# A change to a kernel

A Trainium2 kernel in raw Bass. Each change is traced through the code before it is run; then its result is given, and at the end why.

## The inputs

From the reference program:

~~~python
D_MODEL = 1024
BATCH = 1
SEQ = 256
DEPTH = 2
MIX_WIDTH = D_MODEL
GMLP_WIDTH = MIX_WIDTH // 2
N_GMLP_HEADS = 8
GMLP_HEAD_DIM = GMLP_WIDTH // N_GMLP_HEADS
CHUNK = 128
DIFF_WIDTH = MIX_WIDTH - GMLP_WIDTH
N_DIFF_HEADS = 4
DIFF_V_DIM = DIFF_WIDTH // N_DIFF_HEADS
DIFF_HEAD_DIM = DIFF_V_DIM // 2
BLOCK_Q = 128
IN_WIDTH = 2 * GMLP_WIDTH + 3 * DIFF_WIDTH
D_FF = ((8 * D_MODEL // 3 + 127) // 128) * 128
N_EXPERTS = 8
TOP_K = 2
D_FF_EXPERT = D_FF
N_DENSE = (DEPTH + 1) // 2
N_MOE = DEPTH // 2
N_MOD = 6
EPS = 1e-6
kernel_name = "hybrid_gmlp_diffattn_moe_adaln"
_drawn_inputs = setup_inputs
def setup_inputs(seed: int = 0) -> dict:
    key = jax.random.key(seed)
    ks = jax.random.split(key, 32)
    f32 = jnp.float32
    nrm = lambda k, shape, s: jax.random.normal(k, shape, f32) * s
    D = D_MODEL
    return {
        "x": nrm(ks[0], (BATCH, SEQ, D), 1.0),
        "c": nrm(ks[1], (BATCH, D), 1.0),
        "w_ada": nrm(ks[2], (DEPTH, D, N_MOD * D), 0.5 * D ** -0.5),
        "b_ada": nrm(ks[3], (DEPTH, N_MOD * D), 0.02),
        "norm1_g": 1.0 + nrm(ks[4], (DEPTH, D), 0.02),
        "norm2_g": 1.0 + nrm(ks[5], (DEPTH, D), 0.02),
        "w_in": nrm(ks[6], (DEPTH, D, IN_WIDTH), D ** -0.5),
        "w_out": nrm(ks[7], (DEPTH, MIX_WIDTH, D), MIX_WIDTH ** -0.5),
        "gmlp_vnorm_g": 1.0 + nrm(ks[8], (DEPTH, GMLP_WIDTH), 0.02),
        "gmlp_ws": nrm(ks[9], (DEPTH, N_GMLP_HEADS, CHUNK, CHUNK), CHUNK ** -0.5),
        "gmlp_bs": 1.0 + nrm(ks[10], (DEPTH, N_GMLP_HEADS, CHUNK), 0.1),
        "lam_q1": nrm(ks[11], (DEPTH, DIFF_HEAD_DIM), 0.1),
        "lam_k1": nrm(ks[12], (DEPTH, DIFF_HEAD_DIM), 0.1),
        "lam_q2": nrm(ks[13], (DEPTH, DIFF_HEAD_DIM), 0.1),
        "lam_k2": nrm(ks[14], (DEPTH, DIFF_HEAD_DIM), 0.1),
        "diff_subln_g": 1.0 + nrm(ks[15], (DEPTH, DIFF_V_DIM), 0.02),
        "ffn_w_gate": nrm(ks[16], (N_DENSE, D, D_FF), D ** -0.5),
        "ffn_w_up": nrm(ks[17], (N_DENSE, D, D_FF), D ** -0.5),
        "ffn_w_down": nrm(ks[18], (N_DENSE, D_FF, D), D_FF ** -0.5),
        "w_router": nrm(ks[19], (N_MOE, D, N_EXPERTS), D ** -0.5),
        "moe_w_gate": nrm(ks[20], (N_MOE, N_EXPERTS, D, D_FF_EXPERT), D ** -0.5),
        "moe_w_up": nrm(ks[21], (N_MOE, N_EXPERTS, D, D_FF_EXPERT), D ** -0.5),
        "moe_w_down": nrm(ks[22], (N_MOE, N_EXPERTS, D_FF_EXPERT, D), D_FF_EXPERT ** -0.5),
        "final_g": 1.0 + nrm(ks[23], (D,), 0.02),
    }
def setup_inputs(seed=0):
    import zlib
    import numpy as np
    out = dict(_drawn_inputs(seed))
    spreads = {}
    factors = {'norm1_g': 7.039,
     'norm2_g': 3.762,
     'gmlp_vnorm_g': 8.0,
     'lam_q1': 4.446,
     'lam_k1': 4.929,
     'lam_q2': 6.103,
     'lam_k2': 5.383,
     'diff_subln_g': 25.076,
     'final_g': 8.525}
    for name, (base, spread) in spreads.items():
        noise = np.random.default_rng([zlib.crc32(name.encode()), seed]).standard_normal(out[name].shape)
        drawn = base * np.exp(spread * noise) if base else spread * noise
        out[name] = __import__('jax').numpy.asarray(drawn.astype(out[name].dtype))
    for name, factor in factors.items():
        out[name] = (out[name] * factor).astype(out[name].dtype)
    return out
~~~

## The kernel

This version passes the check below. Parts that the changes do not touch are left out, as marked.

~~~python
import math
from contextlib import ExitStack
import numpy as np
import concourse.bass as bass
from concourse import mybir
from concourse.alu_op_type import AluOpType as ALU
ACT = mybir.ActivationFunctionType
AX = mybir.AxisListType
F32 = mybir.dt.float32
F32R = mybir.dt.float32r
I32 = mybir.dt.int32
U32 = mybir.dt.uint32
P = 128
D = 1024
KT = D // P
SEQ = 256
NT = SEQ // P
# ... lines 18 to 26 left out
NE = 8
FB = 256
NBLK = FF // FB
CB = 512
# ... lines 31 to 38 left out
SPLITS_PER_BLOCK = 6
SLOTS = 96
ROUNDS_MAX = -(-SEQ // SLOTS)
EXPERT_CHUNKS = 3 * NBLK
EXPERT_SPLITS = SPLITS_PER_BLOCK * NBLK
# ... lines 44 to 89 left out
def trunk(nc, t, out):
# ... lines 91 to 101 left out
    S_OUT = [0, 0]
    S_FFN = S_OUT[0] + 4 * (D // CB)
    S_IN[1] = S_FFN + EXPERT_SPLITS
    S_OUT[1] = S_IN[1] + 4 * (INW // CB)
    S_MOE = S_OUT[1] + 4 * (D // CB)
    assert EXPERT_SPLITS % NB_MOE == 0 and NB_MOE == 2 * NB
    def split_in_block(b, q):
        return 0 + q if b == 0 else 4 + (b - 1) * 6 + q
# ... lines 110 to 112 left out
    with ctx:
# ... lines 114 to 200 left out
        gate_of = sb("gate_of", [P, NT, ROUNDS_MAX * NE], offset=o); o += NT * ROUNDS_MAX * NE * 4
# ... lines 202 to 204 left out
        rows_of = sb("rows_of", [P, NT, ROUNDS_MAX * NE + 1, 2], offset=o); o += NT * (ROUNDS_MAX * NE + 1) * 8
# ... lines 206 to 222 left out
        before = sb("before", [P, P], offset=o + FB * 4)
# ... lines 224 to 229 left out
        slot_of = sb("slot_of", [P, NT, ROUNDS_MAX * NE + 1], offset=o); o += 224
# ... lines 231 to 236 left out
        w12 = sb("w12", [P, NT, 2], offset=o); o += 32
        wsum = sb("wsum", [P, NT, 1], offset=o); o += 32
        hit = sb("hit", [P, NT, 2, NE], offset=o); o += NT * 2 * NE * 4
        mask = sb("mask", [P, NT, NE], offset=o); o += 64
        most = sb("most", [P, ROUNDS_MAX], offset=o); o += 32
        rounds_f = sb("rounds_f", [P, ROUNDS_MAX], offset=o); o += 32
# ... lines 243 to 245 left out
        def hi_of(s):
            if s < S_MOE:
                return w_hi[:, s % NB, :]
            b = (s - S_MOE) % NB_MOE
            return more_hi[:, b, :] if b < NB else w_hi[:, (s - NB_MOE) % NB, :]
        def lo_of(s):
            if s < S_MOE:
                return w_lo[:, s % NB, :]
            b = (s - S_MOE) % NB_MOE
# ... lines 255 to 285 left out
        def sum_bank(i):
# ... lines 287 to 289 left out
            if layer == 0 and (layer, j) in BESIDE_IN[layer][:3]:
                return bank[(2 * BESIDE_IN[layer].index((layer, j)) + 1) % 3]
# ... lines 292 to 294 left out
        def sem(name):
            return ctx.enter_context(nc.semaphore(name))
# ... lines 297 to 299 left out
        split_used = sem("split_used")
# ... lines 301 to 333 left out
        g_gelu = sem("g_gelu")
        u_out = sem("u_out")
        ws_mm = sem("ws_mm")
        ws_out = sem("ws_out")
        qk_mm = sem("qk_mm")
        qk_out_a = sem("qk_out_a")
        qk_out_v = sem("qk_out_v")
        vstat_done = sem("vstat_done")
        vstd_done = sem("vstd_done")
        vrstd_done = sem("vrstd_done")
        v_done = sem("v_done")
        vm_mm = sem("vm_mm")
        ua_done = sem("ua_done")
        v_step = sem("v_step")
        v_step2 = sem("v_step2")
        sc_mm = sem("sc_mm")
        negmax = sem("negmax")
        exp_done = sem("exp_done")
        a_done = sem("a_done")
        at_mm = sem("at_mm")
        at_out = sem("at_out")
        o_mm = sem("o_mm")
        o_out = sem("o_out")
        lam_step = sem("lam_step")
        lam_dots = sem("lam_dots")
        lam_exps = sem("lam_exps")
        osq_done = sem("osq_done")
        ostd_done = sem("ostd_done")
        ob_done = sem("ob_done")
        ys_done = sem("ys_done")
        x_step = sem("x_step")
        x_own = sem("x_own")
        out_tile = sem("out_tile")
        down_end = sem("down_end")
        dve_step = sem("dve_step")
        act_step = sem("act_step")
        gu_mm = sem("gu_mm")
        silu_done = sem("silu_done")
        act_done = sem("act_done")
        fT_mm = sem("fT_mm")
        fT_hi_done = sem("fT_hi_done")
        fT_lo_done = sem("fT_lo_done")
        h_sent = sem("h_sent")
        logitT_mm = sem("logitT_mm")
        logitT_out = sem("logitT_out")
        idx_mm = sem("idx_mm")
# ... lines 380 to 385 stand in the diff
        row_now = sem("row_now")
        gather_on = sem("gather_on")
        store_on = sem("store_on")
        yg_in = [sem(f"yg_in{a}") for a in range(NT)]
        y_clear = sem("y_clear")
        first_half = sem("first_half")
        mix_done = sem("mix_done")
        last_pick = sem("last_pick")
        put_mm = sem("put_mm")
        put_done = sem("put_done")
        y_gated = sem("y_gated")
        back_mm = sem("back_mm")
        r_mm = sem("r_mm")
        r_out = sem("r_out")
        logit_mm = sem("logit_mm")
        gap_done = sem("gap_done")
        gexp_done = sem("gexp_done")
        mask_done = sem("mask_done")
        count_mm = sem("count_mm")
        total_mm = sem("total_mm")
        rows_hi_done = sem("rows_hi_done")
        rows_lo_done = sem("rows_lo_done")
        row_no_done = sem("row_no_done")
        pick_mm = sem("pick_mm")
        first_rows = sem("first_rows")
        rounds_done = sem("rounds_done")
        pick_done = sem("pick_done")
        ga_mm = sem("ga_mm")
        ga_hi = sem("ga_hi")
        ga_lo = sem("ga_lo")
        m_sl = sem("m_sl")
        m_ac = sem("m_ac")
        m_tm = sem("m_tm")
        m_th = sem("m_th")
        m_tl = sem("m_tl")
        out_ready = sem("out_ready")
        out_sent = [sem(f"out_sent{a}") for a in range(NT)]
        def kview(ap):
            return ap.rearrange("(k p) n -> p k n", p=P)
        def chunk_source(c):
            kind, layer, j, half = c
            if kind == "ada":
                return kview(t["w_ada"][layer])[:, 4 * half:4 * half + 4, CB * j:CB * j + CB]
            if kind == "in":
                return kview(t["w_in"][layer])[:, 4 * half:4 * half + 4, CB * j:CB * j + CB]
            if kind == "out":
                return kview(t["w_out"][layer])[:, 4 * half:4 * half + 4, CB * j:CB * j + CB]
# ... lines 433 to 485 left out
        def _(sp):
# ... lines 487 to 491 left out
            for n, c in enumerate(STREAM):
                if n >= RING:
# ... lines 494 to 498 left out
                    for past in STREAM[max(n - RING, 0):ahead - RING + 1]:
                        if past[0] == "ada" and (past[1], past[2]) in ADA[:4]:
                            sp.wait_ge(start_read, 2 * ADA.index((past[1], past[2])) + past[3] + 1)
# ... lines 502 to 507 left out
            def load_expert(e, turn):
                for j, (kind, b) in enumerate(EXPERT):
# ... lines 510 to 512 left out
                    sp.wait_ge(split_done, turn * EXPERT_SPLITS + freed(ahead - RING, past))
                    sp.sem_inc(sp_turn, 1)
# ... lines 515 to 521 left out
            n_turns = sp.value_load(rounds[0:1, 0:1], min_val=NE, max_val=ROUNDS_MAX * NE)
# ... lines 523 to 531 left out
        def _(pool):
# ... lines 533 to 554 left out
            def shift_h(i, dst, piece, quarters=(0, 2)):
                for n in quarters:
# ... lines 557 to 559 left out
                    pool.tensor_tensor(dst[:, a, cols], dst[:, a, cols], mod[:, piece, cols], ALU.add).then_inc(h_done, 1)
# ... lines 561 to 568 left out
            def v_squares(layer):
                for a in range(NT):
# ... lines 571 to 573 left out
                    pool.tensor_tensor(vsq[:, a, :], va, va, ALU.mult).then_inc(v_step, 1)
                pool.wait_ge(vgain_in, 16 * (layer + 1))
                pool.wait_ge(a_done, NH * (layer + 1))
                for a in range(NT):
                    pool.wait_ge(v_step, NT * layer + a + 1)
                    va = z[:, a, GW:2 * GW]
                    pool.tensor_tensor(va, va, vgain[:, :], ALU.mult).then_inc(v_step2, 1)
            pool.wait_ge(consts, 6)
            for i, name in enumerate(("lam_q1", "lam_k1", "lam_q2", "lam_k2")):
                broadcast(lam_rows[:, i, :, :], t[name].rearrange("l n -> (l n)"), lam_in)
            load_mixer(0)
            pool.dma_start(w_route[:, :, :], t["w_router"][0].rearrange("(k p) e -> p k e", p=P)).then_inc(route_in, 16)
            shift_h(0, h_tok, SH1)
            load_gain(1)
            load_vgain(0)
            v_squares(0)
            load_gain(2)
            pool.wait_ge(h_scaled, 5)
            load_mixer(1)
            load_gain(3)
            load_vgain(1)
            v_squares(1)
            for a in range(NT):
                for n in (a, 2 + a):
                    wait_quarter(pool, (h_done, h_own), 3, n)
                pool.dma_start(h_rows[P * a:P * a + P, :], m_htok[:, a, :]).then_inc(h_sent, 16)
            pool.memset(raw_before[:, :], 1.0).then_inc(pool_step, 1)
            pool.memset(y_sb[:, :], 0.0).then_inc(pool_step, 1)
            pool.iota(slot_int[:, :], pattern=[[1, P]], base=0, channel_multiplier=0).then_inc(pool_step, 1)
            pool.iota(tok_int[:, 0, :], pattern=[[P, NT]], base=0, channel_multiplier=1).then_inc(pool_step, 1)
            pool.iota(tok_int[:, 1, :], pattern=[[2 * P, NT]], base=-2 * SEQ, channel_multiplier=2).then_inc(pool_step, 1)
            pool.iota(tok_int[:, 2, :], pattern=[[0, NT]], base=2 * SEQ, channel_multiplier=1).then_inc(pool_step, 1)
            pool.wait_ge(pool_step, 11)
            pool.affine_select(out=before[:, :], in_=raw_before[:, :], compare_op=ALU.is_gt, fill=0.0,
                               base=0, pattern=[[1, P]], channel_multiplier=-1).then_inc(consts, 1)
            pool.tensor_copy(slot_no[:, :], slot_int[:, :]).then_inc(consts, 1)
            pool.tensor_copy(tok_row[:, :, :], tok_int[:, :, :]).then_inc(consts, 1)
            load_gain(4)
            def gather_tokens(turn):
                pool.wait_ge(idx_done, turn + 1)
                pool.sem_inc(gather_on, 1)
                pool.indirect_dma_start(out=hg[0:SLOTS, :], out_offset=None, in_=h_rows,
                                        in_offset=bass.IndirectOffsetOnAxis(ap=idx[0:SLOTS, 0:1], axis=0))\
                    .then_inc(hg_in, 16)
            def store_output(turn):
                pool.wait_ge(y_out, turn * 2 + 2)
                pool.wait_ge(row_now, turn + 1)
                pool.sem_inc(store_on, 1)
                pool.indirect_dma_start(out=y_rows, out_offset=bass.IndirectOffsetOnAxis(ap=idx[0:SLOTS, 2:3], axis=0),
                                        in_=y_sb[0:SLOTS, :], in_offset=None).then_inc(y_sent, 16)
            pool.dma_start(y_rows[0:2 * SEQ, :].rearrange("(p r) d -> p r d", r=4),
                           y_sb[:, :].unsqueeze(1).to_broadcast([P, 4, D])).then_inc(y_clear, 16)
            pool.wait_ge(h_sent, 16 * NT)
            pool.wait_ge(y_clear, 16)
# ... lines 628 to 633 stand in the diff
                pool.sem_inc(y_free, 1)
                pool.wait_ge(ga_mm, i * 2 + 2)
                gather_tokens(i + 1)
            store_output(n_last)
# ... lines 638 to 643 stand in the diff
        def _(act):
            steps = [0]
            def then(ins):
                steps[0] += 1
                ins.then_inc(act_step, 1)
                act.wait_ge(act_step, steps[0])
            def split_hi(s, src, like, base=0):
                buffers = NB if s < S_MOE else NB_MOE
                if s >= NB:
                    act.wait_ge(split_used, base + (s - buffers + 1))
                act.activation(like(hi_of(s)), src, ACT.Copy).then_inc(hi_done, 1)
            def flat(ap):
                return ap
            def pairs(ap):
                return ap.rearrange("p (g n) -> p g n", g=2)
            def wait_chunk(kind, n, base=0):
                slot, count = slot_count(kind, n)
                act.wait_ge(chunk_in[slot], base + count)
            def std_of_rows(i, junk):
                for n, (a, half) in enumerate(BY_TILE):
                    if i == 0:
                        act.wait_ge(x_in, 16)
                    else:
                        wait_quarter(act, (x_step, x_own), i - 1, n)
                    cols = slice(CB * half, CB * half + CB)
                    then(act.activation(junk[:, a, cols], x[:, a, cols], ACT.Square, accum_out=ssq[:, half, a:a + 1]))
                    if half == 0:
                        then(act.activation(mean0[:, a:a + 1], ssq[:, 0, a:a + 1], ACT.Identity,
                                            bias=eps_col[:, 0:1], scale=1.0 / D))
                    else:
                        act.activation(std[:, a:a + 1], ssq[:, 1, a:a + 1], ACT.Sqrt, bias=mean0[:, a:a + 1],
                                       scale=1.0 / D).then_inc(std_done, 1)
            def row_square(i, a, half):
                wait_rows(act, (x_step, x_own), i - 1, a, half)
                cols = slice(CB * half, CB * half + CB)
                then(act.activation(junk[:, :], x[:, a, cols], ACT.Square, accum_out=ssq[:, half, a:a + 1]))
                if half == 0:
                    then(act.activation(mean0[:, a:a + 1], ssq[:, 0, a:a + 1], ACT.Identity,
                                        bias=eps_col[:, 0:1], scale=1.0 / D))
                else:
                    act.activation(std[:, a:a + 1], ssq[:, 1, a:a + 1], ACT.Sqrt, bias=mean0[:, a:a + 1],
                                   scale=1.0 / D).then_inc(std_done, 1)
            def router_rows(a, half):
                act.wait_ge(r_mm, 2 * a + half + 1)
                act.activation(r_hT[:, 4 * half:4 * half + 4, P * a:P * a + P],
                               bank[2 * a + half][:, :].rearrange("p (k n) -> p k n", k=4), ACT.Copy).then_inc(r_out, 1)
# ... lines 690 to 744 left out
            def gu_hi(b, q):
# ... lines 746 to 748 left out
                split_hi(S_FFN + split_in_block(b, q), gu_raw(n, q), pairs)
            act.wait_ge(silu_c_done, 1)
            act.activation(silu_b[:, :, :, :], silu_c[:, :].rearrange("p (h k) -> p h k", h=2)[:, :, 0:2]
                           .unsqueeze(3).to_broadcast([P, 2, 2, P]), ACT.Copy).then_inc(silu_b_done, 1)
            act.wait_ge(consts, 5)
            for layer in range(DEPTH):
# ... lines 755 to 774 left out
                def block_done(t):
                    if layer == 0:
                        act.wait_ge(in0_used, 2 * (t + 1))
                    else:
                        act.wait_ge(split_used, S_IN[layer] + 4 * (t + 1))
# ... lines 780 to 912 left out
                if layer == 0:
                    for b in range(NBLK + 1):
# ... lines 915 to 942 left out
                        if b < NBLK:
                            for a in range(NT):
                                if a == 0:
                                    act.wait_ge(gu_mm, b + 1)
                                else:
                                    act.wait_ge(split_used, S_FFN + split_in_block(b, 3) + 1)
# ... lines 949 to 966 left out
            def expert_out(turn):
                act.wait_ge(y_free, turn + 1)
                act.wait_ge(split_used, turn * EXPERT_SPLITS + S_MOE)
                for half in range(2):
                    act.activation(y_sb[0:SLOTS, CB * half:CB * half + CB], bank[half][0:SLOTS, :], ACT.Copy)\
                       .then_inc(y_out, 1)
            then(act.activation(scratch[:, :], eps_col[:, :], ACT.Silu))
            modulation_out()
            def first_hi(i):
                ring = i * (16 * EXPERT_CHUNKS // RING)
                n = N0 + EWHERE[("gate", 0)]
                wait_chunk("gate", n, ring)
                wait_chunk("up", n + 1, ring)
                for q in range(NB):
                    split_hi(S_MOE + split_in_block(0, q), gu_raw(n, q), pairs, i * EXPERT_SPLITS)
            first_hi(0)
            act.wait_ge(pick_mm, 1)
            act.activation(hg[0:SLOTS, 0:CB], bank[2][0:SLOTS, :], ACT.Copy).then_inc(first_rows, 1)
            gathered_hi(0)
            act.wait_ge(rounds_done, 2)
            n_last = act.value_load(rounds[0:1, 1:2], min_val=NE - 1, max_val=ROUNDS_MAX * NE - 1)
            def turn(i, last):
                ring = i * (16 * EXPERT_CHUNKS // RING)
                splits = i * EXPERT_SPLITS
                blocks = i * NBLK
                def silu_of(b):
                    act.wait_ge(split_used, splits + (S_MOE + split_in_block(b, 3) + 1))
                    act.activation(m_silu[0:SLOTS, :], bank[4 + b % 2][0:SLOTS, 0:FB], ACT.Silu).then_inc(m_sl, 1)
                def hidden_hi(b):
                    act.wait_ge(m_tm, blocks + (b + 1))
                    act.activation((mT_hi, mT_hi_end)[b // (NBLK - 1)][:, :], bank[6][:, FB * (b % 2):FB * (b % 2) + 2 * SLOTS], ACT.Copy).then_inc(m_th, 1)
                def down_hi(b, parts=range(2)):
                    n = N0 + EWHERE[("down", b)]
                    wait_chunk("down", n, ring)
                    for c in parts:
                        split_hi(S_MOE + down_split(b, c), down_raw(n, c), flat, splits)
                for b in range(NBLK):
                    n = N0 + EWHERE[("gate", b)]
                    if b:
                        wait_chunk("gate", n, ring)
                        wait_chunk("up", n + 1, ring)
                    for q in range(4):
                        if b or q >= NB:
                            split_hi(S_MOE + split_in_block(b, q), gu_raw(n, q), pairs, splits)
                        if b and q == SILU_AFTER[b]:
                            silu_of(b - 1)
                        if b == 0 and q == 2:
                            expert_out(i)
# ... lines 1015 to 1022 stand in the diff
                            act.activation(y_pairs[a][:, 0, cols], y_pairs[a][:, 0, cols], ACT.Copy,
                                           scale=w12[:, a, 0:1]).then_inc(first_half, 1)
                    if b:
                        down_hi(b - 1)
                        hidden_hi(b - 1)
                silu_of(NBLK - 1)
                down_hi(NBLK - 1, [0])
                hidden_hi(NBLK - 1)
                down_hi(NBLK - 1, [1])
                if last:
                    then(act.activation(scratch[:, :], eps_col[:, :], ACT.Sqrt))
                else:
                    gathered_hi(i + 1)
                    first_hi(i + 1)
            with act.Fori(0, n_last) as i:
                turn(i, False)
            turn(n_last, True)
            std_of_rows(2 * DEPTH, h_tok)
        @blk.vector
        def _(dve):
            steps = [0]
            def then(ins):
                steps[0] += 1
                ins.then_inc(dve_step, 1)
                dve.wait_ge(dve_step, steps[0])
            def split_lo(s, count, src, like, splits=0):
                dve.wait_ge(hi_done, splits + (s + 1))
                dve.tensor_tensor(like(lo_of(s)), src, like(hi_of(s).bitcast(F32)),
                                  ALU.subtract).then_inc(split_done, 1)
            def flat(ap):
                return ap
            def pairs(ap):
                return ap.rearrange("p (g n) -> p g n", g=2)
            ada_no = [0]
            ada_seen = [0]
            def modulation_out(upto_block=None):
                upto_block = ada_no[0] if upto_block is None else upto_block
                for i in range(ada_seen[0], upto_block):
                    layer, j = ADA[i]
                    src = sum_bank(i)
                    if is_scale(i):
                        dve.wait_ge(ada_mm, i + 1)
                        norm_no = 2 * layer + (j // 2 == SC2)
                        if norm_no == 0:
                            dve.wait_ge(gain0_in, 16)
                        else:
                            dve.wait_ge(gain_in, 16 * norm_no)
                        half = j % 2
                        dve.scalar_tensor_tensor(out=mod_block(i), in0=src[:, :], scalar=1.0,
                                                 in1=gain[:, CB * half:CB * half + CB], op0=ALU.add,
                                                 op1=ALU.mult).then_inc(ada_out, 1)
                        dve.wait_ge(ada_out, i + 1)
                        dve.sem_inc(gain_used, 1)
# ... lines 1076 to 1079 left out
            def ada_half(half, tiles=range(4)):
# ... lines 1081 to 1090 left out
                for q in tiles:
                    k = 4 * half + q
                    first = half == 0 and q == start
                    ins = dve.scalar_tensor_tensor(
                        out=acc, in0=raw[:, n % RING, CB * q:CB * q + CB], scalar=silu_c[:, k:k + 1],
                        in1=ada_bias[:, i % 2, :] if first else acc, op0=ALU.mult, op1=ALU.add)
# ... lines 1097 to 1106 left out
            def norm(i, a_piece, b_piece, dst, quarters=range(4)):
                order = BY_HALF if a_piece is not None else BY_TILE
                for n in quarters:
# ... lines 1110 to 1115 left out
                    dve.scalar_tensor_tensor(out=dst[:, a, cols], in0=x[:, a, cols], scalar=rstd[:, a:a + 1],
                                             in1=by, op0=ALU.mult, op1=ALU.mult)\
                       .then_inc(out_ready if a_piece is None else h_scaled, 1)
                    if b_piece is not None and n % 2:
                        dve.wait_ge(h_scaled, 4 * i + n + 1)
                        dve.tensor_tensor(dst[:, a, cols], dst[:, a, cols], mod[:, b_piece, cols], ALU.add).then_inc(h_own, 1)
# ... lines 1122 to 1127 left out
            def row_scaled(i, n, a, half, piece, dst):
                cols = slice(CB * half, CB * half + CB)
                wait_rows(dve, (x_step, x_own), i - 1, a, half)
                dve.tensor_tensor(dst[:, a, cols], x[:, a, cols], mod[:, piece, cols], ALU.mult).then_inc(h_scaled, 1)
            def row_norm(i, n, a, half, piece, dst):
# ... lines 1133 to 1137 left out
                dve.scalar_tensor_tensor(out=dst[:, a, cols], in0=dst[:, a, cols], scalar=rstd[:, a:a + 1],
                                         in1=mod[:, piece, cols], op0=ALU.mult, op1=ALU.add)\
                   .then_inc((h_done, h_own)[a], 1)
            def row_update(stage, order, n, src, piece):
# ... lines 1142 to 1149 left out
                dve.tensor_tensor(ys[:, n % 2, :], src[:, :], mod[:, piece, cols], ALU.mult).then_inc(ys_done, 1)
                dve.wait_ge(ys_done, 4 * stage + n + 1)
                dve.tensor_tensor(x[:, a, cols], x[:, a, cols], ys[:, n % 2, :], ALU.add).then_inc((x_step, x_own)[a], 1)
# ... lines 1153 to 1174 left out
            def gu_lo(b, q):
                n = WHERE[("gate", 0, b, 0)]
                split_lo(S_FFN + split_in_block(b, q), taken(n, q), gu_raw(n, q), pairs)
# ... lines 1178 to 1189 left out
            for layer in range(DEPTH):
# ... lines 1191 to 1193 left out
                def block_done(t):
                    if layer == 0:
                        dve.wait_ge(in0_used, 2 * (t + 1))
                    else:
                        dve.wait_ge(split_used, S_IN[layer] + 4 * (t + 1))
# ... lines 1199 to 1203 left out
                def lambda_dots():
                    dve.wait_ge(lam_in, 64)
                    for i in range(2):
                        then(dve.tensor_tensor(lam_rows[:, 2 * i, :, :], lam_rows[:, 2 * i, :, :],
                                               lam_rows[:, 2 * i + 1, :, :], ALU.mult))
                        dve.tensor_reduce(lam_sum[:, i, :], lam_rows[:, 2 * i, :, :], axis=AX.X, op=ALU.add)\
                           .then_inc(lam_step, 1)
                    dve.wait_ge(lam_step, 2)
                    dve.sem_inc(lam_dots, 1)
                def lambdas():
                    dve.wait_ge(lam_exps, 1)
                    then(dve.tensor_tensor(lam[:, :], lam_exp[:, 0, :], lam_exp[:, 1, :], ALU.subtract))
                    for i in range(DEPTH):
                        then(dve.tensor_scalar(lam[:, i:i + 1], lam[:, i:i + 1], 0.8 - 0.6 * math.exp(-0.3 * i), None, ALU.add))
                def mixer_rows():
                    for g in range(2):
                        dve.wait_ge(ws_mm, 2 * layer + g + 1)
                        dve.tensor_tensor(wsT[:, 4 * g:4 * g + 4, :],
                                          bank[4 + g][:, :].rearrange("p (g n) -> p g n", g=4),
                                          upto[:, :].unsqueeze(1).to_broadcast([P, 4, P]), ALU.mult).then_inc(ws_out, 1)
                    dve.wait_ge(mixer_in, 48 * (layer + 1))
                    lam_init = 0.8 - 0.6 * math.exp(-0.3 * layer)
                    then(dve.tensor_scalar(subln[:, :], subln[:, :], 1.0 - lam_init, None, ALU.mult))
                def gate_sums():
                    for a in range(NT):
                        dve.wait_ge(v_step, NT * layer + a + 1)
                        dve.tensor_reduce(gstat[:, NG * a:NG * a + NG], vsq[:, a, :].rearrange("p (g n) -> p g n", g=NG),
                                          axis=AX.X, op=ALU.add).then_inc(vstat_done, 1)
                def head_max(h):
# ... lines 1233 to 1240 left out
                    dve.tensor_scalar(st[:, 4:8], st[:, 0:4], -DH ** -0.5, None, ALU.mult).then_inc(negmax, 1)
                def head_maps(h):
# ... lines 1243 to 1245 left out
                    then(dve.tensor_tensor(st[:, 14:16], st[:, 14:16], lam[:, layer:layer + 1].to_broadcast([P, 2]), ALU.mult))
                    parts = [slice(0, P), slice(P, 3 * P)]
                    for a in range(NT):
                        ins = dve.tensor_scalar(prob(h, 1, parts[a]), prob(h, 1, parts[a]), st[:, 14 + a:15 + a], None, ALU.mult)
                        if a:
                            then(ins)
                    for a in range(NT):
                        ins = dve.scalar_tensor_tensor(out=prob(h, 0, parts[a]), in0=prob(h, 0, parts[a]),
                                                       scalar=st[:, 12 + a:13 + a], in1=prob(h, 1, parts[a]),
                                                       op0=ALU.mult, op1=ALU.subtract)
# ... lines 1256 to 1320 left out
                def gates_scaled():
                    dve.wait_ge(vrstd_done, layer + 1)
                    for a in range(NT):
                        dve.wait_ge(v_step2, NT * layer + a + 1)
                        vg = z[:, a, GW:2 * GW].rearrange("p (g n) -> p g n", g=NG)
                        dve.tensor_tensor(vg, vg, gstat[:, NG * a:NG * a + NG].unsqueeze(2).to_broadcast([P, NG, GD]),
                                          ALU.mult).then_inc(v_done, 1)
                def heads_scaled(pair):
# ... lines 1329 to 1333 left out
                    for a in range(NT):
                        for h in (2 * pair, 2 * pair + 1):
                            oh = z[:, a, 2 * GW + DV * h:2 * GW + DV * h + DV]
                            dve.scalar_tensor_tensor(out=oh, in0=oh, scalar=gstat[:, 48 + NH * a + h:49 + NH * a + h],
                                                     in1=subln[:, :], op0=ALU.mult, op1=ALU.mult).then_inc(ob_done, 1)
# ... lines 1339 to 1347 left out
                for half in range(2):
                    dve.wait_ge(vm_mm, 2 * layer + half + 1)
                    for g in range(4):
                        gg = 4 * half + g
                        ug = z[:, :, GD * gg:GD * gg + GD]
                        dve.scalar_tensor_tensor(out=ug, in0=bank[6 + half][:, 2 * GD * g:2 * GD * g + 2 * GD].rearrange("p (a n) -> p a n", a=NT),
                                                 scalar=bsT[:, gg:gg + 1], in1=ug, op0=ALU.add, op1=ALU.mult).then_inc(ua_done, 1)
# ... lines 1355 to 1359 left out
                def out_update(order, n):
                    a, half = order[n]
                    if half == 0:
                        dve.wait_ge(split_used, S_OUT[layer] + 6)
                    elif a == 0:
                        dve.wait_ge(out_tile, layer + 1)
                    else:
                        dve.wait_ge(split_used, S_OUT[layer] + 8)
# ... lines 1368 to 1375 left out
                if layer == 0:
# ... lines 1377 to 1397 left out
                    for b in range(NBLK + 1):
# ... lines 1399 to 1425 left out
                        if b < NBLK:
                            for a in range(NT):
                                dve.wait_ge(silu_done, NT * b + a + 1)
                                dve.tensor_tensor(f_act[:, a, :], f_silu[:, a, :], bank[4 + a][:, FB:2 * FB],
                                                  ALU.mult).then_inc(act_done, 1)
# ... lines 1431 to 1434 left out
                    def down_update(n):
                        if n < 3:
                            dve.wait_ge(down_end, n + 1)
                        else:
                            dve.wait_ge(split_used, S_FFN + EXPERT_SPLITS)
# ... lines 1440 to 1483 left out
            then(dve.tensor_tensor(hit[:, :, :, :], slot_no[:, 0:NE].unsqueeze(1).unsqueeze(1).to_broadcast([P, NT, 2, NE]),
                                   top_f[:, :, 0:2].unsqueeze(3).to_broadcast([P, NT, 2, NE]), ALU.is_equal))
            dve.tensor_tensor(mask[:, :, :], hit[:, :, 0, :], hit[:, :, 1, :], ALU.add).then_inc(mask_done, 1)
            dve.wait_ge(gexp_done, 1)
            then(dve.tensor_scalar(wsum[:, :, :], e2[:, :, :], 1.0, None, ALU.add))
            then(dve.reciprocal(w12[:, :, 0:1], wsum[:, :, :]))
            then(dve.tensor_tensor(w12[:, :, 1:2], e2[:, :, :], w12[:, :, 0:1], ALU.mult))
            then(dve.memset(rows_of[:, :, ROUNDS_MAX * NE, :], 0.0))
            then(dve.tensor_copy(rows_of[:, :, 0:ROUNDS_MAX * NE, 0],
                                 tok_row[:, 0, :].unsqueeze(2).to_broadcast([P, NT, ROUNDS_MAX * NE])))
            for again in range(ROUNDS_MAX):
                then(dve.tensor_tensor(rows_of[:, :, NE * again:NE * again + NE, 1], hit[:, :, 1, :],
                                       tok_row[:, 1, :].unsqueeze(2).to_broadcast([P, NT, NE]), ALU.add))
            dve.tensor_copy(idx[:, 2:3], tok_row[:, 2, 0:1]).then_inc(row_now, 1)
            dve.wait_ge(mask_done, 1)
            then(dve.memset(slot_of[:, :, ROUNDS_MAX * NE:ROUNDS_MAX * NE + 1], -1.0))
            dve.wait_ge(count_mm, 1)
            then(dve.scalar_tensor_tensor(out=slot_of[:, :, 0:NE],
                                          in0=bank[4][:, 32:32 + NT * NE].rearrange("p (a e) -> p a e", a=NT),
                                          scalar=1.0, in1=mask[:, :, :], op0=ALU.add, op1=ALU.mult))
            then(dve.tensor_scalar(slot_of[:, :, 0:NE], slot_of[:, :, 0:NE], -1.0, None, ALU.add))
# ... lines 1505 to 1508 left out
            def make_idx(turn):
# ... lines 1510 to 1516 left out
                dve.tensor_scalar(idx[0:SLOTS, 1:2], bank[7][0:SLOTS, 1:2], tok_row[0:SLOTS, 2, 0:1], None, ALU.add)\
# ... lines 1518 to 1525 left out
            for again in range(1, ROUNDS_MAX):
                then(dve.tensor_scalar(slot_of[:, :, NE * again:NE * again + NE], slot_of[:, :, 0:NE],
                                       -1.0 * SLOTS * again, None, ALU.add))
            dve.tensor_tensor(rows_of[:, :, 0:ROUNDS_MAX * NE, 1], rows_of[:, :, 0:ROUNDS_MAX * NE, 1],
                              slot_of[:, :, 0:ROUNDS_MAX * NE], ALU.subtract).then_inc(row_no_done, 1)
            dve.wait_ge(total_mm, 1)
            then(dve.reduce_max(most[:, 0:1], bank[5][:, 64:64 + NE], AX.X))
            for again in range(1, ROUNDS_MAX):
                then(dve.tensor_scalar(rounds_f[:, again:again + 1], most[:, 0:1], float(SLOTS * again), float(NE),
                                       ALU.is_gt, ALU.mult))
            then(dve.tensor_tensor(rounds_f[:, 0:1], rounds_f[:, 1:2], rounds_f[:, 2:3], ALU.add))
            dve.tensor_scalar(rounds[:, 0:1], rounds_f[:, 0:1], float(NE), None, ALU.add).then_inc(rounds_done, 1)
            dve.tensor_scalar(rounds[:, 1:2], rounds_f[:, 0:1], float(NE - 1), None, ALU.add).then_inc(rounds_done, 1)
            def first_lo(i, parts=range(NB)):
                n = N0 + EWHERE[("gate", 0)]
                for q in parts:
                    split_lo(S_MOE + split_in_block(0, q), taken(n, q), gu_raw(n, q), pairs, i * EXPERT_SPLITS)
            dve.wait_ge(pick_mm, 2)
            dve.tensor_copy(hg[0:SLOTS, CB:2 * CB], bank[3][0:SLOTS, :]).then_inc(first_rows, 1)
            first_lo(0, [0])
            make_idx(0)
            dve.wait_ge(ada_out, len(ADA))
            dve.wait_ge(rounds_done, 2)
            n_last = dve.value_load(rounds[0:1, 1:2], min_val=NE - 1, max_val=ROUNDS_MAX * NE - 1)
            gathered_lo(0)
            first_lo(0, [1, 2])
            def turn(i, last):
                splits = i * EXPERT_SPLITS
                blocks = i * NBLK
                def gated(b):
                    dve.wait_ge(m_sl, blocks + (b + 1))
                    dve.tensor_tensor(m_act[0:SLOTS, :], m_silu[0:SLOTS, :], bank[4 + b % 2][0:SLOTS, FB:2 * FB], ALU.mult)\
                       .then_inc(m_ac, 1)
                def hidden_lo(b):
                    end = b // (NBLK - 1)
                    dve.wait_ge(m_th, blocks + (b + 1))
                    dve.tensor_tensor((mT_lo, mT_lo_end)[end][:, :], bank[6][:, FB * (b % 2):FB * (b % 2) + 2 * SLOTS],
                                      (mT_hi, mT_hi_end)[end][:, :].bitcast(F32), ALU.subtract).then_inc(m_tl, 1)
                def down_lo(b, parts=range(2)):
                    n = N0 + EWHERE[("down", b)]
                    for c in parts:
                        split_lo(S_MOE + down_split(b, c), taken(n, c), down_raw(n, c), flat, splits)
                for b in range(NBLK):
                    n = N0 + EWHERE[("gate", b)]
                    for q in range(4):
                        if b or q >= NB:
                            split_lo(S_MOE + split_in_block(b, q), taken(n, q), gu_raw(n, q), pairs, splits)
                        if b and q == SILU_AFTER[b]:
                            gated(b - 1)
                        if b == 0 and q == 3 and not last:
                            make_pick(bass.ds(i + 1, 1))
                        if b == 1 and q == 1 and last:
# ... lines 1578 to 1585 stand in the diff
                gated(NBLK - 1)
                down_lo(NBLK - 1, [0])
                hidden_lo(NBLK - 1)
                down_lo(NBLK - 1, [1])
                if not last:
# ... lines 1591 to 1602 stand in the diff
            def mix_quarter(n):
                a, half = BY_TILE[n]
                cols = slice(CB * half, CB * half + CB)
                both = y_pairs[a][:, 0, cols]
                xs = x[:, a, cols]
                dve.wait_ge(first_half, n + 1)
                dve.scalar_tensor_tensor(out=both, in0=y_pairs[a][:, 1, cols], scalar=w12[:, a, 1:2], in1=both,
                                         op0=ALU.mult, op1=ALU.add).then_inc(mix_done, 1)
                dve.wait_ge(mix_done, 3 * n + 1)
                dve.tensor_tensor(both, both, mod[:, G2, cols], ALU.mult).then_inc(mix_done, 1)
                dve.wait_ge(mix_done, 3 * n + 2)
                dve.tensor_tensor(xs, xs, both, ALU.add).then_inc(mix_done, 1)
            with dve.Fori(0, n_last) as i:
                turn(i, False)
            turn(n_last, True)
            dve.wait_ge(y_sent, n_last * 16 + 16)
            dve.wait_ge(split_used, n_last * EXPERT_SPLITS + (EXPERT_SPLITS + S_MOE))
            for half in range(2):
                cols = slice(CB * half, CB * half + CB)
                dve.tensor_tensor(y_sb[0:SLOTS, cols], bank[half][0:SLOTS, :], mod[0:SLOTS, G2, cols], ALU.mult)\
                   .then_inc(y_gated, 1)
            dve.wait_ge(mix_done, 12)
            for n, (a, half) in enumerate(BY_TILE):
                xs = x[:, a, CB * half:CB * half + CB]
                dve.wait_ge(back_mm, n + 1)
                dve.tensor_tensor(xs, xs, bank[2 + n][:, :], ALU.add).then_inc((x_step, x_own)[n % 2], 1)
            dve.wait_ge(gain_in, 16 * 4)
            norm(4, None, None, h_tok)
        @blk.tensor
        def _(pe):
            def three(dst, a_hi, a_lo, b_hi, b_lo, first, last):
                pe.matmul(dst, a_hi, b_hi, start=first, stop=False)
                pe.matmul(dst, a_lo, b_hi, start=False, stop=False)
                return pe.matmul(dst, a_hi, b_lo, start=False, stop=last)
            def hi_then_lo(products, lo_sem, lo_count):
                for dst, a_hi, a_lo, b_hi, b_lo, first, last in products:
                    pe.matmul(dst, a_hi, b_hi, start=first, stop=False)
                    pe.matmul(dst, a_hi, b_lo, start=False, stop=False)
                pe.wait_ge(lo_sem, lo_count)
                for dst, a_hi, a_lo, b_hi, b_lo, first, last in products:
                    done = pe.matmul(dst, a_lo, b_hi, start=False, stop=last)
                return done
            ada_no = [4]
            def ada_first(i, half):
                dst = bank[7 - i % 2][:, :]
                if half == 0 and i >= 2:
# ... lines 1649 to 1666 left out
            def keep_warm(n, b=7):
                for _ in range(n):
                    pe.matmul(bank[b][:, :].rearrange("p (g n) -> p g n", g=4), ones_r[:, :],
                              ones_r[:, :].unsqueeze(1).to_broadcast([P, 4, P]), start=True, stop=True)
# ... lines 1671 to 1700 left out
            for layer in range(DEPTH):
# ... lines 1702 to 1781 left out
                if layer:
# ... lines 1783 to 1789 left out
                    split_piece(0, 0, 0, 1, 3).then_inc(split_used, 1)
                    split_piece(1, 0, 1, 1).then_inc(split_used, 1)
                    split_piece(2, 0, 2, 1, 4).then_inc(split_used, 1)
                for piece in range(20):
# ... lines 1794 to 1854 left out
                    elif piece > 2:
# ... lines 1856 to 1861 left out
                        last.then_inc(split_used, 1)
# ... lines 1863 to 1865 left out
                def out_piece(piece, tiles=range(NT), rows=None):
# ... lines 1867 to 1886 left out
                    if tiles[-1] == NT - 1:
                        last.then_inc(split_used, 1)
# ... lines 1889 to 1922 left out
                if layer == 0:
                    def gu_piece(b, q, a, rows=None):
                        s = S_FFN + split_in_block(b, q)
# ... lines 1926 to 1947 left out
                    gu_piece(0, 0, 1, 3).then_inc(split_used, 1)
                    gu_piece(0, 1, 1).then_inc(split_used, 1)
                    gu_piece(0, 2, 1, 4).then_inc(split_used, 1)
# ... lines 1951 to 1957 left out
                    for b in range(NBLK + 1):
                        for q in range(4):
                            if q == 3 and b and BESIDE_FFN[b - 1] and BESIDE_FFN[b - 1] not in SUM_AFTER_FFN:
                                ada_sum()
                            if b < NBLK and (b or q > 2):
# ... lines 1963 to 1968 left out
                                last.then_inc(split_used, 1)
                            if q == 1 and 0 < b < NBLK:
                                hidden_turned(b - 1)
                        if b:
# ... lines 1973 to 1982 left out
                            if b < NBLK:
                                for c in range(2):
# ... lines 1985 to 1987 left out
                                    last.then_inc(split_used, 1)
                                    if b == NBLK - 1 and c == 0:
                                        hidden_turned(b)
                            else:
# ... lines 1992 to 1994 left out
                                down_piece(0, 1, 1).then_inc(split_used, 1)
                                down_piece(1, 1, 1).then_inc(split_used, 1)
# ... lines 1997 to 2060 left out
            n_last = pe.value_load(rounds[0:1, 1:2], min_val=NE - 1, max_val=ROUNDS_MAX * NE - 1)
            def turn(i, final):
                splits = i * EXPERT_SPLITS
# ... lines 2064 to 2071 left out
                for b in range(NBLK + 1):
                    for q in range(4):
                        if b < NBLK:
                            s = S_MOE + split_in_block(b, q)
# ... lines 2076 to 2089 left out
                            last.then_inc(split_used, 1)
# ... lines 2091 to 2103 left out
                    if b:
                        pe.wait_ge(m_th, blocks + b)
                        for c in range(2):
                            s = S_MOE + down_split(b - 1, c)
# ... lines 2108 to 2121 left out
                            last.then_inc(split_used, 1)
                            if b == NBLK - 1 and c == 0:
                                hidden_turned(b)
            with pe.Fori(0, n_last) as i:
                turn(i, False)
            turn(n_last, True)
# ... lines 2128 to 2149 left out
~~~

## The check

Each version is built for the chip and then run in the instruction-level simulator with its race detector on. The run must end, and the outputs must be finite and agree with the reference within bounds. A version can fail by a data race, a semaphore race, a deadlock, NaN or inf, wrong values, a read of memory that it has not written, or a refusal by the build. The simulator fills memory that was never written with NaN and refuses most reads of bytes that still belong to an earlier tile.

## Change 1, to the kernel above

~~~diff
--- before.py
+++ after.py
@@ -380,6 +380,7 @@
         idx_done = sem("idx_done")
         hg_in = sem("hg_in")
         y_out = sem("y_out")
+        gates_made = sem("gates_made")
         y_sent = sem("y_sent")
         y_free = sem("y_free")
         row_next = sem("row_next")
@@ -628,6 +629,15 @@
             pool.sem_inc(y_free, 1)
             pool.wait_ge(rounds_done, 2)
             n_last = pool.value_load(rounds[0:1, 1:2], min_val=NE - 1, max_val=ROUNDS_MAX * NE - 1)
+            pool.tensor_tensor(gate_of[:, :, 0:NE], hit[:, :, 0, :], w12[:, :, 0:1].to_broadcast([P, NT, NE]), ALU.mult)\
+                .then_inc(gates_made, 1)
+            pool.tensor_tensor(hit[:, :, 1, :], hit[:, :, 1, :], w12[:, :, 1:2].to_broadcast([P, NT, NE]), ALU.mult)\
+                .then_inc(gates_made, 1)
+            pool.wait_ge(gates_made, 2)
+            pool.tensor_tensor(gate_of[:, :, 0:NE], gate_of[:, :, 0:NE], hit[:, :, 1, :], ALU.add).then_inc(gates_made, 1)
+            pool.wait_ge(gates_made, 3)
+            for again in range(1, ROUNDS_MAX):
+                pool.tensor_copy(gate_of[:, :, NE * again:NE * again + NE], gate_of[:, :, 0:NE]).then_inc(gates_made, 1)
             with pool.Fori(0, n_last) as i:
                 store_output(i)
                 pool.wait_ge(y_sent, i * 16 + 16)
@@ -638,6 +648,8 @@
             pool.wait_ge(y_sent, n_last * 16 + 16)
             pool.sem_inc(y_free, 1)
             for a in range(NT):
+                pool.wait_ge(split_used, n_last * EXPERT_SPLITS + (S_MOE + split_in_block((4, 7)[a], 3) + 1))
+                pool.sem_inc(store_on, 1)
                 pool.dma_start(y_pairs[a][:, :, :], y_rows[2 * P * a:2 * P * a + 2 * P, :].rearrange("(p c) d -> p c d", c=2))\
                     .then_inc(yg_in[a], 16)
         @blk.scalar
@@ -1015,8 +1027,8 @@
                     if last and b == 4:
                         act.wait_ge(put_mm, 1)
                         act.activation(put[0:SLOTS, :], bank[7][0:SLOTS, 0:NT * P], ACT.Copy).then_inc(put_done, 1)
-                    if last and b in (5, 6):
-                        a = b - 5
+                    if last and b in (6, 9):
+                        a = b // 3 - 2
                         act.wait_ge(yg_in[a], 16)
                         for half in range(2):
                             cols = slice(CB * half, CB * half + CB)
@@ -1578,8 +1590,8 @@
                             weighted_pick(i)
                         if b == 3 and q == 0 and not last:
                             make_idx(i + 1)
-                        if last and b in (6, 7, 8, 9) and q == 2:
-                            mix_quarter(b - 6)
+                        if last and b in (7, 8, 10, 11) and q == 2:
+                            mix_quarter((7, 8, 10, 11).index(b))
                     if b:
                         down_lo(b - 1)
                         hidden_lo(b - 1)
@@ -1591,12 +1603,7 @@
                     gathered_lo(i + 1)
                     first_lo(i + 1)
             def weighted_pick(i):
-                for a in range(NT):
-                    then(dve.tensor_scalar(gate_of[:, a, 0:NE], hit[:, a, 0, :], w12[:, a, 0:1], None, ALU.mult))
-                    then(dve.scalar_tensor_tensor(out=gate_of[:, a, 0:NE], in0=hit[:, a, 1, :], scalar=w12[:, a, 1:2],
-                                                  in1=gate_of[:, a, 0:NE], op0=ALU.mult, op1=ALU.add))
-                for again in range(1, ROUNDS_MAX):
-                    then(dve.tensor_copy(gate_of[:, :, NE * again:NE * again + NE], gate_of[:, :, 0:NE]))
+                dve.wait_ge(gates_made, 3 + ROUNDS_MAX - 1)
                 for a in range(NT):
                     dve.tensor_scalar(pick_last[:, a, :], slot_no[:, 0:SLOTS], slot_of[:, a, bass.ds(i, 1)],
                                       gate_of[:, a, bass.ds(i, 1)], ALU.is_equal, ALU.mult).then_inc(last_pick, 1)
~~~

### Trace

1. The hunks, in order.
- Hunk 1 adds the semaphore `gates_made`.
- Hunk 2 adds five GpSimd instructions after `pool.wait_ge(rounds_done, 2)`. They read `hit` and `w12`, write `gate_of`, overwrite `hit[:, :, 1, :]`, and increment `gates_made`.
- Hunk 3 adds, before each `y_pairs[a]` load, a wait on `split_used` and `pool.sem_inc(store_on, 1)`.
- Hunk 4 moves the ScalarE scaling of `y_pairs[a][:, 0, cols]` from b = 5, 6 to b = 6, 9. It touches `yg_in` and `first_half`.
- Hunk 5 moves `mix_quarter` from b in (6, 7, 8, 9) to b in (7, 8, 10, 11). It touches `mix_done`, `x` and `y_pairs`.
- Hunk 6 removes the VectorE build of `gate_of` and adds `dve.wait_ge(gates_made, 3 + ROUNDS_MAX - 1)`.

2. Constants. The reference gives D_FF = ((8·1024 // 3 + 127) // 128)·128. 8192 // 3 = 2730, 2730 + 127 = 2857, 2857 // 128 = 22, so D_FF = 2816. The line that sets `FF` is left out. The expert weights are 2816 wide and `FB = 256`, so `NBLK = FF // FB` = 11. `EXPERT_SPLITS` = 66. `ROUNDS_MAX` = ⌈256/96⌉ = 3. The assert `EXPERT_SPLITS % NB_MOE == 0` with `NB_MOE == 2 * NB` agrees: `first_lo` runs parts [0] and then [1, 2], so NB = 3, NB_MOE = 6, and 66 % 6 = 0.

3. Hunk 2, legality and size. `gate_of`, `hit` and `w12` are all `sb(...)` tensors in SBUF, so GpSimd touches no PSUM. The shapes are [128, 2, 8] on every operand, with `w12[:, :, 0:1]` broadcast to that. The copies write columns 8:16 and 16:24 of a 24-column tensor, inside its bounds. One more semaphore is small growth, and the total cannot be formed because some declarations are left out.

4. Hunk 2, reads. Are `hit` and `w12` written before GpSimd reads them? VectorE writes both through `then(...)`, which waits on `dve_step` for each to complete. The two increments of `rounds_done` come later in the same stream, and GpSimd waits for `rounds_done` ≥ 2. That wait orders both reads behind their writers.

5. Hunk 2, the overwrite of `hit[:, :, 1, :]`. It has two printed readers. The loop `rows_of[..., 1] = hit[:, :, 1, :] + tok_row` runs under `then`. The `mask` add increments `mask_done`, and `dve.wait_ge(mask_done, 1)` follows. Both have completed before the `rounds_done` increments are issued. The first two new instructions touch disjoint bytes: one reads `hit[:, :, 0, :]` and writes `gate_of`, the other works on `hit[:, :, 1, :]`. Any reader of `hit` inside `make_pick` or `make_idx` sits in lines left out.

6. Hunk 2, the counts. `gates_made` reaches 2 after the two products, 3 after the add, and 5 after two copies. `wait_ge(gates_made, 2)` needs both products, and `wait_ge(gates_made, 3)` needs the add. VectorE waits for 3 + 3 − 1 = 5, the full count. The value is gate = hit0·w0 + hit1·w1, as in the removed block. The removed block held only `then` waits, whose counter `steps` is a build-time number and stays consistent. GpSimd's `y_free` increment comes before the new block, so nothing upstream is held back by it.

7. Hunk 3, the wait. `split_in_block(4, 3)` = 4 + 3·6 + 3 = 25, so a = 0 waits for n_last·66 + S_MOE + 26. `split_in_block(7, 3)` = 43, so a = 1 waits for offset 44. Both lie below 66 and belong to the last turn.
- Can a cycle form? TensorE needs ScalarE's `split_hi` and VectorE's `split_lo` up to b = 4, or b = 7.
- ScalarE waits for `yg_in[0]` at b = 6, after its splits of block 6, and for `yg_in[1]` at b = 9. Both come later than the splits TensorE needs.
- VectorE's `mix_quarter(0)` at b = 7, q = 2 waits for `first_half` ≥ 1, made at ScalarE's b = 6, which rests only on offset 26.
- `split_lo(7, 3)` follows, offset 44 is reached, and the a = 1 load is issued.
These waits form no cycle.

8. Hunk 3, `store_on`. It now gains two increments after the last `store_output`. No wait on `store_on` is printed; any such wait is in lines left out. The printed code shows no ambiguity there.

9. Hunk 4. For b = 6, a = 6 // 3 − 2 = 0. For b = 9, a = 9 // 3 − 2 = 1. ScalarE's loop is `for b in range(NBLK)`, 0 to 10, and both values occur. `first_half` reaches 2 at b = 6 and 4 at b = 9. The half order matches `BY_TILE` as used in `std_of_rows`, where half 0 must precede half 1 within a tile.

10. Hunk 5, the trips. VectorE's loop in `turn` is `for b in range(NBLK):`, so b runs from 0 to 10. The last turn goes as follows.
- b = 7, q = 2: `mix_quarter(0)`, needs `first_half` ≥ 1, raises `mix_done` to 3.
- b = 8: `mix_quarter(1)`, needs `first_half` ≥ 2, raises `mix_done` to 6.
- b = 10: `mix_quarter(2)`, needs `first_half` ≥ 3, which is made at ScalarE's b = 9, and raises `mix_done` to 9.
- b = 11 does not occur. Only TensorE's loop is `range(NBLK + 1)`; VectorE's is not.
So `mix_quarter(3)` is never emitted. The code after the loop (`gated(NBLK - 1)`, `down_lo`, `hidden_lo`) does not call it. In the passing version b = 6, 7, 8, 9 all lay inside 0 to 10 and gave 4 × 3 = 12 increments.

11. The consequence. Only `mix_quarter` increments `mix_done` in the printed code, three times per call and only when `last` holds. After the turns VectorE issues the two `y_gated` products and then reaches `dve.wait_ge(mix_done, 12)`. The semaphore holds 9 and no later instruction raises it, since the only writer is VectorE itself. VectorE stops there for ever. The final `x_step` and `x_own` increments never come, so ScalarE's `std_of_rows(2 * DEPTH, h_tok)` waits as well and `out_ready` is never raised.

12. Hunk 6. `weighted_pick(i)` runs at b = 1, q = 1 of the last turn and reads `gate_of[:, a, ds(i, 1)]` with i = n_last ≤ 23, inside 24 columns, after the wait for 5. The GpSimd block precedes its loop and depends on nothing from the turns, so the wait is met.

13. Weighing. The new GpSimd accesses are ordered by `rounds_done` and `gates_made`. The moved loads are later than before and close without a cycle. A semaphore fault on `store_on` would need an unseen wait and is only possible. The missing fourth `mix_quarter` is certain on every schedule given NBLK = 11: `mix_done` stays at 9 against a wait for 12. The wrong values from the unmixed quarter never reach an output, because the run does not end. The forecast is a deadlock at `dve.wait_ge(mix_done, 12)`.

Verdict before the run: it deadlocks (chance of passing: 3 in 100).

### Result

The version deadlocked.

~~~text
DeadlockException: Deadlock detected!
simulate(): machine quiescent with 8 timeline(s) still parked — deadlock:
  The program has branches, so an instruction said to be still to come may never run.
  Core 0: DVE is stuck at I-4755 (EventSemaphore, just before kernel.py:1635): mix_done (Sem207) is 9 and must be >= 12. Everything found on this core that adds to it has run; DVE I-4717 (TensorTensor, kernel.py:1621) is the last in program order.
  Core 0: SP is stuck at I-859 (DMACopy, kernel.py:529): out_ready (Sem236) is 0 and must be >= 2. DVE I-4767 (TensorScalarPtr, kernel.py:1128) would add 1, but comes 7 instructions after I-4755, where DVE is stuck; 3 more instructions would add to it.
  Core 0: PL is stuck at I-8466 (EventSemaphore, just after kernel.py:653): barrier_Pool_Activation_PE_DVE_SP_gather (Sem96) is 1 and must be >= 4. SP I-8463 (Drain, just after kernel.py:529) would add 1, but comes 4 instructions after I-859, where SP is stuck; 2 more instructions would add to it.
  Core 0: PE is stuck at I-8460 (EventSemaphore, just after kernel.py:2139): barrier_Pool_Activation_PE_DVE_SP_release (Sem97) is 0 and must be >= 1. PL I-8467 (EventSemaphore) would add 4, but comes 1 instruction after I-8466, where PL is stuck.
  Core 0: ACT is stuck at I-2631 (Activation, kernel.py:681): x_step (Sem177) is 6 and must be >= 7. DVE I-4756 (TensorTensor, kernel.py:1635) would add 1, but comes 1 instruction after I-4755, where
~~~

## Trying a fix

Steps 10 and 11 found this fault. DVE's `mix_done` is 9 and must be >= 12 because b = 11 never occurs, so `mix_quarter(3)` is missing. A repair must emit the fourth quarter inside the loop, once `first_half` can reach 4. ScalarE's (6, 9) are in range.

~~~diff
--- before.py
+++ after.py
@@ -1591,6 +1591,6 @@
                         if b == 3 and q == 0 and not last:
                             make_idx(i + 1)
-                        if last and b in (7, 8, 10, 11) and q == 2:
-                            mix_quarter((7, 8, 10, 11).index(b))
+                        if last and (b, q) in ((7, 2), (8, 2), (10, 2), (10, 3)):
+                            mix_quarter(((7, 2), (8, 2), (10, 2), (10, 3)).index((b, q)))
                     if b:
                         down_lo(b - 1)
~~~

All four pairs occur, so `mix_done` reaches 12 before its wait. At b = 10, quarters 2 and 3 need `first_half` of 3 and 4, both made at ScalarE's b = 9, which needs nothing from VectorE's later mixes. Quarter order and the waits inside `mix_quarter` stay the same. What remains is a second fault in the tail after the old stop, or in left-out users of `store_on`; the first run reported neither. Chance of passing: 90 in 100.

The patched version passed the check.

The run confirms that four emitted quarters let the program end with right outputs; the patched version was not run on a chip. This cures the fault with no added wait. It gives up the separate blocks for quarters 2 and 3, which now share b = 10. "A repair must emit the fourth quarter inside the loop" is too strict: a call after the loop, before the wait for 12, would also raise the count. The GpSimd hunk was not tested alone.

## Why change 1 failed

The deciding rule comes from the code: a wait for a fixed count is met only if the increments that can run without first passing that wait reach the count. Before the change the tuple (6, 7, 8, 9) lay inside VectorE's loop, so four calls gave the 12.

A chip would hang too (not run), because the increments are absent from the program. The Trainium skill, Debugging Trainium Hangs, lists unsatisfiable semaphore waits as a usual cause.

The trace in hindsight. Steps 10 and 11 decided the case, and both hold. Step 2 inferred `NBLK` = 11 with the `FF` line left out, and the run agrees. Steps 5 and 8 rested on left-out lines: readers of `hit` in `make_pick` or `make_idx`, and waits on `store_on`. The patched version keeps the GpSimd block and the `pool.sem_inc(store_on, 1)` line and passes, so neither doubt led to a failure in the simulator; that is not a run on a chip. Step 7 is too narrow where it says that `first_half` at b = 6 "rests only on offset 26": the load also stands behind `pool.wait_ge(y_sent, n_last * 16 + 16)`, whose last store needs `y_out` from b = 0 of the last turn. That adds no cycle. The trace named no second certain fault, and none showed.

To carry over. When calls are moved to other loop indices, check each index against the range of that engine's own loop, then recount the increments emitted against every fixed wait on the semaphore.
